# A change to a kernel

A Trainium2 kernel in raw Bass. Each change is traced through the code before it is run; then its result is given, and at the end why.

## The inputs

From the reference program:

~~~python
D_MODEL = 1024
BATCH = 1
SEQ = 1024
DEPTH = 1
CONV_CH = D_MODEL // 2
CONV_WIDTH = 31
DA_HEADS = 4
DA_HEAD_DIM = 64
DA_V_DIM = 2 * DA_HEAD_DIM
ATTN_W = DA_HEADS * DA_V_DIM
N_BRANCH = 2
COL_CONV = 2 * CONV_CH
COL_Q = DA_HEADS * 2 * DA_HEAD_DIM
COL_K = DA_HEADS * 2 * DA_HEAD_DIM
COL_V = ATTN_W
COL_GATE = N_BRANCH * D_MODEL
IN_COLS = COL_CONV + COL_Q + COL_K + COL_V + COL_GATE
N_GROUPS = 4
EXPERTS_PER_GROUP = 8
N_EXPERTS = N_GROUPS * EXPERTS_PER_GROUP
TOP_K_IN_GROUP = 2
D_EXPERT = D_MODEL // 2
Q_BLOCK = 128
ROW_BLOCK = 128
EPS = 1e-6
HEAD_DIM = 64
RWKV_HEADS = 4
RWKV_N = 64
RWKV_W = RWKV_HEADS * RWKV_N
RWKV_DECAY_RANK = 64
RWKV_AAA_RANK = 64
RWKV_GATE_RANK = 128
RWKV_LN_EPS = 64e-5
MLSTM_HEADS = 4
MLSTM_DV = 64
MLSTM_DK = 32
MLSTM_W = MLSTM_HEADS * MLSTM_DV
MLSTM_CONV = 4
MLSTM_CHUNK = 64
GATE_SOFTCAP = 15.0
SWA_Q_HEADS = 4
SWA_KV_HEADS = 2
SWA_WINDOW = 128
SWA_W = SWA_Q_HEADS * HEAD_DIM
SWA_KV_W = SWA_KV_HEADS * HEAD_DIM
FOX_HEADS = 4
def setup_inputs(seed=0):
    out = dict(first_inputs(seed))
    for name, value in second_inputs(seed + 1).items():
        if name != "x":
            out[name + "_2"] = value
    return out
def setup_inputs(seed=0):
    import zlib
    import numpy as np
    out = dict(_drawn_inputs(seed))
    spreads = {}
    factors = {'lambda_q1': 3.038,
     'b_router_group': 3.118,
     'b_router_expert': 3.335,
     'rwkv_w_up_2': 4.029,
     'rwkv_ln_b_2': 6.377,
     'mlstm_conv_b_2': 4.361,
     'mlstm_b_i_2': 8.0,
     'swa_sinks_2': 42.885,
     'ffn_conv_b_2': 5.223}
    for name, (base, spread) in spreads.items():
        noise = np.random.default_rng([zlib.crc32(name.encode()), seed]).standard_normal(out[name].shape)
        drawn = base * np.exp(spread * noise) if base else spread * noise
        out[name] = jnp.asarray(drawn.astype(out[name].dtype))
    for name, factor in factors.items():
        out[name] = (out[name] * factor).astype(out[name].dtype)
    return out
~~~

## The kernel

This version passes the check below. Parts that the changes do not touch are left out, as marked.

~~~python
import math
from contextlib import ExitStack
import numpy as np
import concourse.bass as bass
from concourse import mybir
F32 = mybir.dt.float32
F32R = mybir.dt.float32r
I32 = mybir.dt.int32
U32 = mybir.dt.uint32
ACT = mybir.ActivationFunctionType
ALU = mybir.AluOpType
AX = mybir.AxisListType.X
P = 128
S = 1024
D = 1024
NT = S // P
KT = D // P
HALF = 512
EPS = 1e-6
# ... lines 20 to 35 left out
DFF = 2816
FFT = DFF // P
# ... lines 38 to 96 left out
    def __init__(self, nc, A, out, ctx):
        self.nc, self.A, self.out, self.ctx = nc, A, out, ctx
        self.ps = ctx.enter_context(nc.psum_tensor("banks", [P, 8, HALF], F32))
        self.sems = []
        self.tables = {}
# ... lines 102 to 110 left out
    def sem(self, name):
        self.sems.append(self.nc.alloc_semaphore(name))
        return self.sems[-1]
# ... lines 114 to 117 left out
    def sb(self, scope, name, shape, dt=F32, side=None):
        return scope.enter_context(self.nc.sbuf_tensor(name, shape, dt, side=side))
    @staticmethod
    def fetch_rows(sp, first, weight, *landed):
        for b in range(2):
            sp.dma_start(first[:, b, :], weight[0][b * P:(b + 1) * P, 0:HALF]).then_inc(landed[b % len(landed)], 16)
    def dram(self, name, shape, dt=F32):
        return self.nc.dram_tensor(name, shape, dt).ap()
# ... lines 126 to 129 left out
        tile, row, _ = self.vplaces[name]
# ... lines 131 to 134 left out
    nc, A = K.nc, K.A
    tiles = vector_places()[1]
    x_landed = [K.sem(f"x_landed{h}") for h in range(2)]
    zeroed, landed, const_landed = K.sem("rows_zeroed"), K.sem("rows_landed"), K.sem("const_landed")
    turned, lam_landed, lam_dot, lam_exp = K.sem("rows_turned"), K.sem("lam_landed"), K.sem("lam_dot"), K.sem("lam_exp")
    squared, meaned, rooted = K.sem("n1_squared"), K.sem("n1_meaned"), K.sem("n1_rooted")
    loads = 0
    with ExitStack() as scope, nc.Block() as block:
        rows = K.sb(scope, "vector_rows", [P, tiles, P])
# ... lines 144 to 147 left out
        junk = K.sb(scope, "n1_junk", [P, D])
        ss = K.row_squares
# ... lines 150 to 170 left out
        def _(pe):
            pe.wait_ge(const_landed, 16)
            pe.wait_ge(landed, 16 * len(sources))
            for t in range(tiles):
                mm = nc.tensor.transpose(K.ps[:, 0, t * P:(t + 1) * P], rows[:, t, :], K.const("ident"))
            mm.then_inc(turned, 1)
# ... lines 177 to 213 left out
def norm_and_turn(K, tag, x, gain, hi, lo, room, landed=None, keep=None):
    nc = K.nc
    squared, meaned, rooted, rated, begun = (K.sem(f"{tag}_{n}") for n in ("squared", "meaned", "rooted", "rated", "begun"))
    scaled, turned, gained, rounded = (K.sem(f"{tag}_{n}") for n in ("scaled", "turned", "gained", "rounded"))
    with ExitStack() as scope, nc.Block() as block:
        junk = None if landed is None else K.sb(scope, f"{tag}_junk", [P, D])
        ss = K.row_squares
        rstd = K.sb(scope, f"{tag}_rstd", [P, NT])
        xn = K.sb(scope, f"{tag}_xn", [P, 2, D])
# ... lines 223 to 226 left out
            def _(sp):
                sp.dma_start(keep.rearrange("(t p) d -> p t d", p=P), x[:]).then_inc(x_kept, 16)
                sp.wait_ge(x_kept, 16)
# ... lines 230 to 259 left out
            def times_gain(t, b):
                dve.wait_ge(turned, t + 3)
                nc.vector.tensor_tensor(whole[:, b], K.ps[:, 2 * b:2 * b + 2, :].rearrange("p c (k n) -> p (c k) n", n=P),
                                        gain.unsqueeze(2).to_broadcast([P, KT, P]), ALU.mult).then_inc(gained, 1)
            def rest(t, b):
                tokens = bass.ds(t * P, P)
                dve.wait_ge(rounded, t + 1)
                nc.vector.tensor_tensor(lo[:, :, tokens], whole[:, b], hi[:, :, tokens].bitcast(F32), ALU.subtract)
                dve.drain()
# ... lines 269 to 294 left out
    def __init__(self, K, tag, x, rstd, gain, hi, lo, whole, xn):
        self.K, self.x, self.rstd, self.gain, self.hi, self.lo, self.xn = K, x, rstd, gain, hi, lo, xn
        self.whole = whole.rearrange("p b (k n) -> p b k n", k=KT)
        self.scaled, self.turned, self.gained, self.rounded, self.parted = (K.sem(f"{tag}_{n}") for n in
            ("scaled", "turned", "gained", "rounded", "parted"))
# ... lines 300 to 315 left out
    def times_gain(self, dve, t):
        b = t % 2
        dve.wait_ge(self.turned, t + 1)
        self.K.nc.vector.tensor_tensor(self.whole[:, b], self.K.ps[:, 4 + 2 * b:6 + 2 * b, :].rearrange("p c (k n) -> p (c k) n", n=P),
                                       self.gain.unsqueeze(2).to_broadcast([P, KT, P]), ALU.mult).then_inc(self.gained, 1)
    def rest(self, dve, t):
        tokens = slice(t * P, (t + 1) * P)
        dve.wait_ge(self.rounded, t + 1)
        self.K.nc.vector.tensor_tensor(self.lo[:, :, tokens], self.whole[:, t % 2], self.hi[:, :, tokens].bitcast(F32),
                                       ALU.subtract).then_inc(self.parted, 1)
        dve.drain()
# ... lines 327 to 343 left out
    def first_units(self, pe, split, banks, w_hi, w_lo, projected, halves=True):
        mm = self.K.nc.tensor.matmul
# ... lines 346 to 370 left out
        self.y, self.junk, self.weights, self.dest, self.results, self.keep = y, junk, weights, dest, results, keep
        self.SLOTS = y.shape[1]
        self.gathered = [K.sem(f"{tag}_gathered{t}") for t in range(NT)]
        self.added, self.squared, self.meaned, self.rooted, self.rated = (K.sem(f"{tag}_{n}") for n in
            ("added", "squared", "meaned", "rooted", "rated"))
        self.x_kept = K.sem(f"{tag}_x_kept")
# ... lines 377 to 388 left out
    def square(self, act, q):
        for t in (2 * q, 2 * q + 1):
            act.wait_ge(self.added, t + 1)
            self.K.nc.scalar.activation(self.junk, self.x[:, t, :], ACT.Square, accum_out=self.rstd[:, t:t + 1])
            act.drain()
        act.sem_inc(self.squared, 1)
    def root(self, act, q):
        pair = self.rstd[:, 2 * q:2 * q + 2]
        act.wait_ge(self.meaned, q + 1)
        self.K.nc.scalar.activation(pair, pair, ACT.Sqrt).then_inc(self.rooted, 1)
# ... lines 399 to 459 left out
def project_columns(K, tag, weight, h_hi, h_lo, units, slabs, norm, w, gates=None, stores=None, beside=None):
# ... lines 461 to 465 left out
    landed = [K.sem(f"{tag}_landed{b}") for b in range(2)]
    rounded, split, projected, chunked, kept, gates_kept = (K.sem(f"{tag}_{n}") for n in
        ("rounded", "split", "projected", "chunked", "kept", "gates_kept"))
    SLOTS = 4
    stored = [K.sem(f"{tag}_stored{b}") for b in range(SLOTS)] if stores else []
    with ExitStack() as scope, nc.Block() as block:
        w_hi = K.sb(scope, f"{tag}_w_hi", [P, 2, KT * P], F32R)
        w_lo = K.sb(scope, f"{tag}_w_lo", [P, 2, KT * P], F32R)
# ... lines 474 to 625 left out
    A_UNITS, SLABS, B_UNITS, SLOTS = 2 * CT, 3, 2 * KT, 4
# ... lines 627 to 635 left out
    landed = [K.sem(f"p_landed{b}") for b in range(2)]
    stored = [K.sem(f"p_stored{b}") for b in range(SLOTS)]
    rounded, split, projected, chunked, kept, gated, convolved = (K.sem(f"p_{n}") for n in
        ("rounded", "split", "projected", "chunked", "kept", "gated", "convolved"))
# ... lines 640 to 655 left out
        w_hi = K.sb(scope, "p_w_hi", [P, 2, KT * P], F32R)
        w_lo = K.sb(scope, "p_w_lo", [P, 2, KT * P], F32R)
        stage = K.sb(scope, "p_stage", [P, SLOTS, HALF])
        c_rstd = K.sb(scope, "cn_rstd", [P, S])
        ss = K.sb(scope, "qk_ss", [P, NT, GROUPS_QK])
        rstd = K.sb(scope, "qk_rstd", [P, NT, GROUPS_QK])
# ... lines 662 to 809 left out
        def _(pool):
            for n in range(CHUNKS_BEFORE + B_UNITS):
                pool.wait_ge(rounded, n + 1)
                nc.gpsimd.tensor_tensor(w_lo[:, n % 2, 0:size(n)], w[:, n % 2, 0:size(n)], w_hi[:, n % 2, 0:size(n)].bitcast(F32),
                                        ALU.subtract).then_inc(split, 1)
# ... lines 815 to 833 left out
            def times_gain(t):
                dve.wait_ge(q_turned, t + 1)
                tt(x[:, :, t * P:(t + 1) * P], K.ps[:, 4 + 2 * (t % 2):6 + 2 * (t % 2), :].rearrange("p c (k n) -> p (c k) n", n=P),
                   K.qk_gain[:].unsqueeze(2).to_broadcast([P, 2 * HEADS, P]), ALU.mult).then_inc(q_kept, 1)
# ... lines 838 to 877 left out
def group_norm_and_turn(K, tag, src, groups, gain, dst, gate=None):
# ... lines 879 to 881 left out
    squared, summed, meaned, rooted, scaled, turned, kept = (K.sem(f"{tag}_{n}") for n in
        ("squared", "summed", "meaned", "rooted", "scaled", "turned", "kept"))
    with ExitStack() as scope, nc.Block() as block:
        sq = K.sb(scope, f"{tag}_sq", [P, 2, width])
        ss = K.sb(scope, f"{tag}_ss", [P, NT, groups])
        rstd = K.sb(scope, f"{tag}_rstd", [P, NT, groups])
        xn = K.sb(scope, f"{tag}_xn", [P, 2, width])
# ... lines 889 to 947 left out
def soft_attention(K, tag, q_tiles, k_tiles, values, v_col, dv, o, paired, exps_room, turned_room, decay=None):
    nc = K.nc
    pairs = q_tiles.shape[1]
# ... lines 951 to 969 left out
        low = K.sb(scope, f"{tag}_low", [P, 2, NT])
# ... lines 971 to 1152 left out
            def fill(dst, value):
                ones = K.const("ones")[0:HD, 0:1].to_broadcast([HD, S])
                for n in range(4):
                    nc.vector.tensor_scalar(dst[other(n % 2), n, :], ones, value, None, ALU.mult)
# ... lines 1157 to 1182 left out
    nc, A = K.nc, K.A
# ... lines 1184 to 1188 left out
    landed = [K.sem(f"m_landed{b}") for b in range(2)]
# ... lines 1190 to 1192 left out
     o_split) = (K.sem(f"m_{n}") for n in ("rounded", "split", "projected", "gated", "conv_rounded", "conv_split", "squared", "summed",
                                           "meaned", "rooted", "scaled", "turned", "gained", "o_rounded", "o_split"))
    with ExitStack() as scope, nc.Block() as block:
        w_hi = K.sb(scope, "m_w_hi", [P, 2, CT * P], F32R)
        w_lo = K.sb(scope, "m_w_lo", [P, 2, CT * P], F32R)
# ... lines 1198 to 1201 left out
        ss = K.sb(scope, "m_ss", [P, NT, HEADS])
        rstd = K.sb(scope, "m_rstd", [P, NT, HEADS])
# ... lines 1204 to 1249 left out
            def fill(n):
                act.wait_ge(landed[n % 2], 16 * (n // 2) + 16)
                nc.scalar.activation(w_hi[:, n % 2, :], w[:, n % 2, :], ACT.Copy).then_inc(rounded, 1)
# ... lines 1253 to 1271 left out
        def _(pool):
            for n in range(2 * C):
                pool.wait_ge(rounded, n + 1)
                nc.gpsimd.tensor_tensor(w_lo[:, n % 2, :], w[:, n % 2, :], w_hi[:, n % 2, :].bitcast(F32), ALU.subtract).then_inc(split, 1)
# ... lines 1276 to 1299 left out
            def rest(t):
                dve.wait_ge(o_rounded, t + 1)
                tt(o_lo[:, :, t * P:(t + 1) * P], whole[:, t % 2].rearrange("p (k n) -> p k n", n=P), o_hi[:, :, t * P:(t + 1) * P].bitcast(F32), ALU.subtract).then_inc(o_split, 1)
# ... lines 1303 to 1329 left out
    nc, A = K.nc, K.A
    NL = GROUPS + EXPERTS
    landed, slab_landed = [K.sem(f"wo_landed{b}") for b in range(2)], [K.sem(f"wo_slab_landed{b}") for b in range(2)]
    x_landed, rounded, split, slab_rounded, slab_split, chunked, projected = (K.sem(f"wo_{n}") for n in
        ("x_landed", "rounded", "split", "slab_rounded", "slab_split", "chunked", "projected"))
    added, squared, meaned, rooted, scaled, turned, kept, routed, biased = (K.sem(f"r_{n}") for n in
        ("added", "squared", "meaned", "rooted", "scaled", "turned", "kept", "routed", "biased"))
    r_landed = K.sem("r_landed")
    stored = [K.sem(f"r_stored{b}") for b in range(2)]
    with ExitStack() as scope, nc.Block() as block:
        w, v = K.sb(scope, "wo_w", [P, 2, HALF]), K.sb(scope, "wo_v", [P, 2, HALF])
        def raw(k):
            return first[:, k, :] if k < 2 else w[:, k % 2, :]
        w_hi, w_lo = (K.sb(scope, f"wo_w_{part}", [P, 2, HALF], F32R) for part in ("hi", "lo"))
# ... lines 1344 to 1472 left out
            def add(t):
                dve.wait_ge(projected, NT + t)
                tt(x[:, t, HALF:D], x[:, t, HALF:D], K.ps[:, t % 2, :], ALU.add).then_inc(added, 1)
# ... lines 1476 to 1503 left out
    def __init__(self, K, scope):
        self.K = K
        self.ring = K.sb(scope, "e_ring", [P, self.SLOTS, D])
        self.landed = [K.sem(f"e_landed{s}") for s in range(self.SLOTS)]
        self.x = K.sb(scope, "e_x", [P, 2, D])
        self.gathered = [K.sem(f"e_gathered{b}") for b in range(2)]
# ... lines 1510 to 1528 left out
        def _(dve):
            nc.vector.memset(nothing[:], 0.0).then_inc(zeroed, 1)
        @block.sync
        def _(sp):
            sp.wait_ge(zeroed, 1)
            width = nothing.shape[1]
            sp.dma_start(results[sure * P:ROWS].rearrange("(p b) (c d) -> p (b c) d", p=P, d=width),
                         nothing[:].unsqueeze(1).to_broadcast([P, (BLOCKS - sure) * D // width, width])).then_inc(cleared, 16)
# ... lines 1537 to 1667 left out
        def _(pool):
            pool.wait_ge(indexed, 1)
            for b in range(2):
                pool.indirect_dma_start(experts.x[:, b, :], None, expert_rows, bass.IndirectOffsetOnAxis(ap=index[:, b:b + 1], axis=0)) \
                    .then_inc(experts.gathered[b], 16)
# ... lines 1673 to 1703 left out
def run_experts(K, rows, index, expert_of_block, pairs, results, experts, cleared, z_first):
    nc, A = K.nc, K.A
    SLOTS, PARTS, LEAD = ExpertWeights.SLOTS, 8, 4
# ... lines 1707 to 1713 left out
    with ExitStack() as scope, nc.Block() as block:
# ... lines 1715 to 1751 left out
            def load(name, block, i, b, j):
                n, slot, _ = stream(i, b, j)
                e = experts.expert(sp, expert_of_block, block)
                experts.load(sp, name, e, range(slot, slot + 4), n + 1, w_split)
# ... lines 1756 to 1841 left out
        def _(act):
# ... lines 1843 to 1847 left out
            def round_step(i, b, j):
                n, slot, part = stream(i, b, j)
# ... lines 1850 to 1902 left out
            for b in range(2):
                act.wait_ge(stored[b], used * 16 + 16)
                act.sem_inc(ended, 1)
        @block.vector
        def _(dve):
            tt = nc.vector.tensor_tensor
            def split_w(n, slot, part):
                dve.wait_ge(w_rounded, n + 1)
                tt(w_lo[:, part, :], experts.ring[:, slot, :], w_hi[:, part, :].bitcast(F32), ALU.subtract).then_inc(w_split, 1)
            def split_x(n, b):
                dve.wait_ge(x_rounded, n + 1)
                tt(xT_lo[:, b], x_banks, xT_hi[:, b].bitcast(F32), ALU.subtract).then_inc(x_kept, 1)
# ... lines 1915 to 1919 left out
            def split_mid(blocks):
                dve.wait_ge(mid_rounded, blocks)
                tt(midT_lo[:].rearrange("p k n -> p (k n)"), mid_bank, midT_hi[:].rearrange("p k n -> p (k n)").bitcast(F32),
                   ALU.subtract).then_inc(mid_kept, 1)
# ... lines 1924 to 1933 left out
            dve.sem_inc(w_split, SLOTS + LEAD)
# ... lines 1935 to 1941 left out
            with dve.Fori(0, BLOCKS // 2) as i:
                with dve.If(i < used):
                    step(i, 0)
                with dve.If(i + 1 < used):
                    step(i, 1)
            for j in range(4):
                if j == 1:
                    gate_up(used * 2, tail(used, 0)[0])
# ... lines 1950 to 2013 stand in the diff
            for t in range(NT):
                sp.wait_ge(added, t + 1)
                sp.dma_start(out[t * P:(t + 1) * P, :], x[:, t, :]).then_inc(stored, 16)
            if not squares:
                sp.wait_ge(stored, 16 * NT)
        @block.tensor
        def _(pe):
            mm = nc.tensor.matmul
            def product(t, b, first, last):
                bank, tokens = K.ps[:, t, :], slice(t * P, (t + 1) * P)
                mm(bank, s_hi[:, b, tokens], w_hi[:, b, :], start=first, stop=False)
                mm(bank, s_hi[:, b, tokens], w_lo[:, b, :], start=False, stop=False)
                return mm(bank, s_lo[:, b, tokens], w_hi[:, b, :], start=False, stop=last)
            def chunk(q, b, s, first=False, last=False):
                pe.wait_ge(split, q * 4 + (2 * b + 6))
                for t in range(NT):
                    if first and s:
                        pe.wait_ge(kept, t + 1)
                    done = product(t, b, first, last)
                    if t == NT - 1:
                        done.then_inc(chunked, 1)
                    elif last:
                        done.then_inc(projected, 1)
            pe.sem_inc(chunked, 2)
# ... lines 2038 to 2046 left out
            with pe.Fori(pairs + 1, LAST - 1) as q:
                for b in range(2):
                    chunk(q, b, 1)
            pe.wait_ge(split, LAST * 4 + 8)
            for t in range(NT):
                for b in range(4):
                    done = product(t, b, False, b == 3)
                done.then_inc(projected, 1)
        @block.scalar
# ... lines 2056 to 2065 stand in the diff
            def row_square(t):
                act.wait_ge(added, t + 1)
                if t:
# ... lines 2069 to 2082 stand in the diff
                if t == NT - 1:
                    act.wait_ge(chunked, depth + 2)
                else:
                    act.wait_ge(projected, t + 1)
                half_square(0, t)
            fill(pairs, 1, 1)
            with act.Fori(1, pairs - 1) as i:
# ... lines 2090 to 2096 stand in the diff
                act.wait_ge(projected, NT + t)
                half_square(1, t)
                act.wait_ge(meaned, t + 1)
                nc.scalar.activation(rstd[:, t:t + 1], rstd[:, t:t + 1], ACT.Sqrt).then_inc(rooted, 1)
                if squares and t:
                    row_square(t - 1)
            if squares:
                row_square(NT - 1)
                act.wait_ge(row_squared, NT)
        @block.vector
        def _(dve):
            tt = nc.vector.tensor_tensor
            def rest(q, b, slot, raw, c):
# ... lines 2110 to 2123 stand in the diff
            rest(pairs, 0, 0, w[:, 0, :], 0)
            dve.wait_ge(gain_landed, 16)
            for t in range(NT):
                times_gain(0, t)
            rest(pairs, 1, 1, w[:, 1, :], 1)
            with dve.Fori(1, pairs - 1) as i:
                for b in range(2):
                    rest(i + pairs, b, b, w[:, b, :], i * 2 + b)
            for b in range(2):
                rest(LAST, b, 2 + b, w[:, b, :], depth - 2 + b)
            nc.vector.tensor_scalar(ss[:, 0, :], ss[:, 0, :], 1.0 / D, EPS, ALU.mult, ALU.add)
            dve.wait_ge(x_landed, 16)
            dve.drain()
            for t in range(NT):
                times_gain(1, t)
                nc.vector.scalar_tensor_tensor(rstd[:, t:t + 1], ss[:, 1, t:t + 1], 1.0 / D, ss[:, 0, t:t + 1], ALU.mult, ALU.add) \
                    .then_inc(meaned, 1)
                dve.wait_ge(rooted, t + 1)
                nc.vector.reciprocal(rstd[:, t:t + 1], rstd[:, t:t + 1])
                dve.drain()
# ... lines 2144 to 2149 stand in the diff
    KH, NH, RING = KT // 2, NT // 2, 5
    LAST = FFT - 1
    order = [(0, 1), (0, 2), (1, 1), (1, 2), (0, 5), (0, 6), (0, 7), (0, 3), (1, 5), (0, 4), (1, 6), (1, 3), (1, 7)] \
        + [step for j in range(2, FFT) for step in ((j, 1), (j - 1, 4), (j, 5), (j, 6), (j, 2), (j, 3), (j, 7))] + [(LAST, 4)]
    at = {step: n for n, step in enumerate(order)}
    landed = [K.sem(f"u_landed{b}") for b in range(2)]
    scaled, turned, gained, own_rounded, own_parted, lowered, chained, crossed, sum_rounded, sum_parted = (K.sem(f"u_{n}") for n in
        ("scaled", "turned", "gained", "own_rounded", "own_parted", "lowered", "chained", "crossed", "sum_rounded", "sum_parted"))
    meaned, rooted, rated = (K.sem(f"u_{n}") for n in ("meaned", "rooted", "rated"))
    summed, rounded, split, made, copied, x_taken, b_taken, c_taken, d_taken, kept, filtered, gelued, done, stored, fetched = (
        K.sem(f"u_{n}") for n in ("summed", "rounded", "split", "made", "copied", "x_taken", "b_taken", "c_taken", "d_taken",
                                  "kept", "filtered", "gelued", "done", "stored", "fetched"))
    ss = K.row_squares
    gain = K.vec("norm_ffn_pre_2", 0, KT)
    with ExitStack() as scope, nc.Block() as block:
        own_hi, own_lo = (K.sb(scope, f"u_own_{part}", [P, 3, KH, HALF], F32R) for part in ("hi", "lo"))
        w = K.sb(scope, "u_w", [P, 2, 2, KT, P])
        w_hi, w_lo = (K.sb(scope, f"u_w_{part}", [P, RING, KH, P], F32R) for part in ("hi", "lo"))
# ... lines 2168 to 2173 left out
        w_sums = [w_sum[:], flat[:, 5 * S:7 * S].rearrange("p (m k n) -> p m k n", m=4, k=KH)]
# ... lines 2175 to 2181 left out
        def bank(j, m):
            return K.ps[:, 4 * (j % 2) + BANK[m], :]
        def left(j, m):
# ... lines 2185 to 2197 left out
        def _(sp):
            def load(j):
                for up_half in range(2):
                    cols = columns(j)
                    sp.dma_start(w[:, j % 2, up_half], w_up[:, :, up_half * DFF + cols.start:up_half * DFF + cols.stop]).then_inc(landed[j % 2], 16)
            def store(j):
                sp.wait_ge(done, j + 1)
                sp.dma_start(rows[columns(j), :], c).then_inc(stored, 16)
            def fetch(b):
                sp.wait_ge(b_taken, FFT - 1 + b)
                sp.dma_start(first[:, b, :], A["ffn_w_down_2"][0][b * P:(b + 1) * P, 0:HALF]).then_inc(fetched, 16)
# ... lines 2209 to 2223 left out
        def _(pe):
# ... lines 2225 to 2233 left out
            def right(part, m, k, q):
# ... lines 2235 to 2240 left out
            def product(j, m, q=None):
# ... lines 2242 to 2257 left out
                out, opens = bank(j, m), m in (1, 7, 5, 6)
# ... lines 2259 to 2285 left out
        def _(pool):
            tt = nc.gpsimd.tensor_tensor
            def lower(u):
                low = slice(0, KH)
# ... lines 2290 to 2292 left out
            def chain(u):
                t, low, high = NH + u, slice(0, KH), slice(KH, KT)
# ... lines 2295 to 2320 left out
        def _(act):
            def fill(n):
# ... lines 2323 to 2336 left out
            def round_own(t):
                act.wait_ge(gained, t + 1)
                if t < NH:
                    out, src = own_hi[:, 0:2, :, t * P:(t + 1) * P], tile_of(t).rearrange("p (h k) n -> p h k n", h=2)
# ... lines 2341 to 2396 left out
            def fill(n):
                if n >= len(order):
                    return
                dve.wait_ge(rounded, n + 1)
                tt(w_lo[:, n % RING], left(*order[n]), w_hi[:, n % RING].bitcast(F32), ALU.subtract).then_inc(split, 1)
            def times_gain(t):
                b = t % 2
                dve.wait_ge(turned, t + 1)
                tt(tile_of(t), K.ps[:, 4 + 2 * b:6 + 2 * b, :].rearrange("p c (k n) -> p (c k) n", n=P),
                   gain.unsqueeze(2).to_broadcast([P, KT, P]), ALU.mult).then_inc(gained, 1)
# ... lines 2407 to 2502 left out
class MixerGates:
# ... lines 2504 to 2513 left out
    def on_sync_first(self, sp):
        Z, R, A = self.Z, self.R, self.K.A
# ... lines 2516 to 2536 left out
    def on_vector(self, dve, m):
# ... lines 2538 to 2540 left out
        CAP, DK = 15.0, 32
# ... lines 2542 to 3142 left out
def rwkv_chunks(K, zm, W, scratch, y, band_rows, out):
    nc = K.nc
    H, N = 4, 64
# ... lines 3146 to 3314 left out
            def root(t):
                act.wait_ge(varied, t + 1)
                nc.scalar.activation(var[:, t % 2], var[:, t % 2], ACT.Sqrt).then_inc(rooted, 1)
# ... lines 3318 to 3423 left out
def first_block(K, x, weights, dest, z_scope):
# ... lines 3425 to 3427 left out
    with ExitStack() as outer:
        nothing, cleared = K.sb(outer, "nothing", [P, 256]), K.sem("e_cleared")
        with ExitStack() as right:
            with ExitStack() as inner:
# ... lines 3432 to 3445 left out
                first = x[:, NT - 1, :].rearrange("p (b n) -> p b n", b=2)
# ... lines 3447 to 3459 left out
def mixers(K, x, combining, h_hi, h_lo, z_first, h_scope, y_scope):
    nc = K.nc
    both = ("hi", "lo")
    R = {name: K.dram(name, (RW, S)) for name in ("fox_q", "fox_k", "swa_q", "swa_k", "mlstm_o")}
# ... lines 3464 to 3470 left out
    with ExitStack() as scope:
        sb = lambda name, shape: K.sb(scope, name, shape)
        gates = sb("z_gates", [P, 3, S])
        Z = {"mlstm": sb("z_mlstm", [P, 2, 3 + S]), "gates": gates[0:4]}
        K.tables["rwkv_consts"] = sb("rwkv_table", [P, K.A["rwkv_consts"].shape[1]])
        with ExitStack() as inner:
            z, zm = K.sb(inner, "z_rwkv", [P, 8, 1 + S]), x
            Z["rwkv"] = z
            W = {"kk": K.sb(inner, "rwkv_kk", [P, 2, S]), "whole": K.sb(inner, "rwkv_whole", [P, 2, S // CHUNK])}
# ... lines 3480 to 3488 left out
            yT = K.sb(y_scope, "yT", [P, KT, S], side="right")
# ... lines 3490 to 3500 left out
        values = Z["values"]
# ... lines 3502 to 3520 left out
def build(nc, A, out):
    with ExitStack() as ctx:
        K = Kernel(nc, A, out, ctx)
        K.place_vectors()
        x_kept, x_mixed = K.dram("x_kept", (S, D)), K.dram("x_mixed", (S, D))
        h_scope, y_scope = ctx.enter_context(ExitStack()), ctx.enter_context(ExitStack())
        with ExitStack() as scope:
# ... lines 3528 to 3532 left out
            h_hi, h_lo = (K.sb(h_scope, f"h2_{part}", [P, KT, S], F32R, side="right") for part in ("hi", "lo"))
            yT = mixers(K, x, (weights, dest, results, x_kept), h_hi, h_lo, z_first, h_scope, y_scope)
        with ExitStack() as scope:
            xn, first = K.sb(scope, "u_xn", [P, 2, S]), K.sb(scope, "u_first", [P, 2, HALF])
            f_rows = K.dram("ffn_rows", (DFF, S))
            with ExitStack() as inner:
# ... lines 3539 to 3552 stand in the diff
        "norm_mix_pre_2", "norm_mix_post_2", "norm_ffn_pre_2", "norm_ffn_post_2", "rwkv_mu_2", "rwkv_w0_2", "rwkv_w_up_2",
        "rwkv_a0_2", "rwkv_a_up_2", "rwkv_g_up_2", "rwkv_k_k_2", "rwkv_k_a_2", "rwkv_r_k_2", "rwkv_ln_w_2", "rwkv_ln_b_2",
        "mlstm_conv_w_2", "mlstm_conv_b_2", "mlstm_b_i_2", "mlstm_b_f_2", "mlstm_norm_2", "swa_sinks_2", "fox_b_f_2", "rel_bias_2",
        "ffn_w_up_2", "ffn_conv_w_2", "ffn_conv_b_2", "ffn_w_down_2"]
def kernel(**inputs):
# ... lines 3558 to 3563 left out
    for name, a in given.items():
        arrays[f"in_{name}_dram"] = a
        A[name] = nc.dram_tensor(f"in_{name}_dram", a.shape, mybir.dt.from_np(a.dtype), kind="ExternalInput").ap()
# ... lines 3567 to 3570 left out
~~~

## The check

Each version is built for the chip and then run in the instruction-level simulator with its race detector on. The run must end, and the outputs must be finite and agree with the reference within bounds. A version can fail by a data race, a semaphore race, a deadlock, NaN or inf, wrong values, a read of memory that it has not written, or a refusal by the build. The simulator fills memory that was never written with NaN and refuses most reads of bytes that still belong to an earlier tile.

## Change 1, to the kernel above

~~~diff
--- before.py
+++ after.py
@@ -1950,64 +1950,42 @@
                 if j == 2:
                     split_mid(used * 2)
                 split_w(*tail(used, j))
-def project_and_add(K, tag, srcT, depth, weight, gain_row, x, y, src, out, squares=False, first=None, rows=None, head=None):
+def project_and_add(K, tag, srcT, depth, weight, gain_row, x, y, src, out, squares=False, aside=None):
     nc = K.nc
     landed = [K.sem(f"{tag}_landed{b}") for b in range(2)]
     gain_landed, x_landed, stored = K.sem(f"{tag}_gain_landed"), K.sem(f"{tag}_x_landed"), K.sem(f"{tag}_stored")
     rounded, split, chunked, projected, squared, kept, meaned, rooted, added, row_squared = (K.sem(f"{tag}_{n}") for n in
         ("rounded", "split", "chunked", "projected", "squared", "kept", "meaned", "rooted", "added", "row_squared"))
     pairs = depth // 2
-    row_landed = [K.sem(f"{tag}_row_landed{b}") for b in range(2)] if rows is not None else None
-    own = 16 if first is None else 0
     ahead = min(NT // 2 + 2, pairs - 1)
     LAST = 2 * pairs - 1
     with ExitStack() as scope, nc.Block() as block:
         w = K.sb(scope, f"{tag}_w", [P, 2, HALF])
-        opening = w if first is None else first
         w_hi, w_lo = (K.sb(scope, f"{tag}_w_{part}", [P, 4, HALF], F32R) for part in ("hi", "lo"))
         s_hi, s_lo = (K.sb(scope, f"{tag}_s_{part}", [P, 4, S], F32R) for part in ("hi", "lo"))
         gain = K.sb(scope, f"{tag}_gain", [P, D])
         junk = K.sb(scope, f"{tag}_junk", [P, D])
         ss = K.sb(scope, f"{tag}_ss", [P, 2, NT])
         rstd = K.sb(scope, f"{tag}_rstd", [P, NT])
-        def source(c):
-            return head[:, c, :] if head is not None and isinstance(c, int) and c < 2 else srcT[:, c, :]
+        if aside is not None:
+            @block.gpsimd
+            def _(pool):
+                aside.on_gpsimd(pool)
         @block.sync
         def _(sp):
             def load(q, b, s, c):
                 row = sp.snap(c * P)
                 sp.wait_ge(split, q * 4 + (2 * b + 1))
                 sp.dma_start(w[:, b, :], weight[0][bass.ds(row, P), s * HALF:(s + 1) * HALF]).then_inc(landed[b], 16)
-            def load_rows(i):
+            K.fetch_rows(sp, w, weight, *landed)
+            with sp.Fori(1, pairs) as i:
                 for b in range(2):
-                    c = 2 * i + b
-                    if i >= 2:
-                        sp.wait_ge(row_landed[b], 16 * (i - 1))
-                    sp.dma_start(srcT[:, c, :], rows[c * P:(c + 1) * P, :]).then_inc(row_landed[b], 16)
-            if first is None:
-                K.fetch_rows(sp, w, weight, *landed)
-            if rows is None:
-                with sp.Fori(1, pairs) as i:
-                    for b in range(2):
-                        load(i, b, 0, i * 2 + b)
-            else:
-                for i in range(1, pairs):
-                    for b in range(2):
-                        sp.wait_ge(split, 4 * i + 2 * b + 1)
-                        sp.dma_start(w[:, b, :], weight[0][(2 * i + b) * P:(2 * i + b + 1) * P, 0:HALF]).then_inc(landed[b], 16)
-                    if i == 1:
-                        load_rows(1)
-                    if i + 1 < pairs:
-                        load_rows(i + 1)
+                    load(i, b, 0, i * 2 + b)
             sp.dma_start(gain[:], gain_row.to_broadcast([P, D])).then_inc(gain_landed, 16)
-            if first is None:
-                sp.dma_start(x[:], src.rearrange("(t p) d -> p t d", p=P)).then_inc(x_landed, 16)
+            sp.dma_start(x[:], src.rearrange("(t p) d -> p t d", p=P)).then_inc(x_landed, 16)
             with sp.Fori(0, ahead) as i:
                 for b in range(2):
                     load(i + pairs, b, 1, i * 2 + b)
-            if first is not None:
-                sp.wait_ge(split, (pairs + NT // 2 - 1) * 4 + 8)
-                sp.dma_start(x[:], src.rearrange("(t p) d -> p t d", p=P)).then_inc(x_landed, 16)
             with sp.Fori(ahead, pairs) as i:
                 for b in range(2):
                     load(i + pairs, b, 1, i * 2 + b)
@@ -2056,10 +2034,10 @@
         def _(act):
             copy = lambda out, a: nc.scalar.activation(out, a, ACT.Copy).then_inc(rounded, 1)
             def fill(q, b, c):
-                act.wait_ge(landed[b], q * 16 + own)
+                act.wait_ge(landed[b], q * 16 + 16)
                 act.wait_ge(chunked, q * 2 + (b + 1))
                 copy(w_hi[:, b, :], w[:, b, :])
-                copy(s_hi[:, b, :], source(c))
+                copy(s_hi[:, b, :], srcT[:, c, :])
             def half_square(s, t):
                 act.drain()
                 nc.scalar.activation(junk[:, 0:HALF], K.ps[:, t, :], ACT.Square, accum_out=ss[:, s, t:t + 1]).then_inc(squared, 1)
@@ -2069,14 +2047,11 @@
                     act.wait_ge(row_squared, t)
                 nc.scalar.activation(junk[:], x[:, t, :], ACT.Square, accum_out=K.row_squares[:, t:t + 1]).then_inc(row_squared, 1)
             for b in range(2):
-                if first is None:
-                    act.wait_ge(landed[b], 16)
-                copy(w_hi[:, b, :], opening[:, b, :])
-                copy(s_hi[:, b, :], source(b))
+                act.wait_ge(landed[b], 16)
+                copy(w_hi[:, b, :], w[:, b, :])
+                copy(s_hi[:, b, :], srcT[:, b, :])
             with act.Fori(1, pairs) as i:
                 for b in range(2):
-                    if rows is not None:
-                        act.wait_ge(row_landed[b], i * 16)
                     fill(i, b, i * 2 + b)
             fill(pairs, 0, 0)
             for t in range(NT):
@@ -2090,7 +2065,7 @@
                 for b in range(2):
                     fill(i + pairs, b, i * 2 + b)
             for b in range(2):
-                act.wait_ge(landed[b], LAST * 16 + own)
+                act.wait_ge(landed[b], LAST * 16 + 16)
                 copy(w_hi[:, 2 + b, :], w[:, b, :])
                 copy(s_hi[:, 2 + b, :], srcT[:, depth - 2 + b, :])
             for t in range(NT):
@@ -2110,14 +2085,14 @@
                 dve.wait_ge(rounded, q * 4 + (2 * b + 1))
                 tt(w_lo[:, slot, :], raw, w_hi[:, slot, :].bitcast(F32), ALU.subtract).then_inc(split, 1)
                 dve.wait_ge(rounded, q * 4 + (2 * b + 2))
-                tt(s_lo[:, slot, :], source(c), s_hi[:, slot, :].bitcast(F32), ALU.subtract).then_inc(split, 1)
+                tt(s_lo[:, slot, :], srcT[:, c, :], s_hi[:, slot, :].bitcast(F32), ALU.subtract).then_inc(split, 1)
             def times_gain(s, t):
                 cols = slice(s * HALF, (s + 1) * HALF)
                 dve.wait_ge(squared, s * NT + t + 1)
                 tt(y[:, t, cols], K.ps[:, t, :], gain[:, cols], ALU.mult).then_inc(kept, 1)
             dve.sem_inc(split, 4)
             for b in range(2):
-                rest(0, b, b, opening[:, b, :], b)
+                rest(0, b, b, w[:, b, :], b)
             with dve.Fori(1, pairs) as i:
                 for b in range(2):
                     rest(i, b, b, w[:, b, :], i * 2 + b)
@@ -2144,6 +2119,260 @@
                 nc.vector.scalar_tensor_tensor(x[:, t, :], y[:, t, :], rstd[:, t:t + 1], x[:, t, :], ALU.mult, ALU.add) \
                     .then_inc(added, 1)
     return stored
+class DownSums:
+    def __init__(self, K, scope, sums):
+        self.K, self.sums = K, sums
+        self.landed, self.stored = [K.sem(f"t_landed{b}") for b in range(2)], K.sem("t_stored")
+        self.raw, self.out = K.sb(scope, "t_raw", [P, 2, 2, D]), K.sb(scope, "t_out", [P, 4, HALF])
+    def on_gpsimd(self, pool):
+        K, tt, out = self.K, self.K.nc.gpsimd.tensor_tensor, self.out
+        weight = K.A["ffn_w_down_2"][0].rearrange("(h k p) n -> p h k n", h=2, p=P)
+        target = self.sums.rearrange("m (k p) n -> p k m n", p=P)
+        def load(k):
+            pool.dma_start(self.raw[:, k % 2], weight[:, :, k, :]).then_inc(self.landed[k % 2], 16)
+        load(0)
+        for k in range(FFT // 2):
+            if k + 1 < FFT // 2:
+                load(k + 1)
+            pool.wait_ge(self.landed[k % 2], 16 * (k // 2 + 1))
+            (b11, b12), (b21, b22) = ([self.raw[:, k % 2, h, c * HALF:(c + 1) * HALF] for c in range(2)] for h in range(2))
+            if k:
+                pool.wait_ge(self.stored, 16 * k)
+            tt(out[:, 0], b12, b11, ALU.subtract)
+            tt(out[:, 2], b22, b12, ALU.subtract)
+            pool.drain()
+            tt(out[:, 1], b22, out[:, 0], ALU.subtract)
+            pool.drain()
+            tt(out[:, 3], b21, out[:, 1], ALU.subtract)
+            pool.drain()
+            pool.dma_start(target[:, k], out[:]).then_inc(self.stored, 16)
+        pool.wait_ge(self.stored, 16 * (FFT // 2))
+def ffn_down(K, f, head, rows, first, sums, y, src, out):
+    nc, A = K.nc, K.A
+    weight, gain_row = A["ffn_w_down_2"][0], A["norm_ffn_post_2"]
+    DEPTH, SLOTS, H = FFT // 2, 4, NT // 2
+    PRODUCTS = (1, 2, 5, 6, 7, 3, 4)
+    steps = [(i, k) for i in range(7) for k in range(DEPTH)]
+    LAST = len(steps) - 1
+    landed, row_landed = ([K.sem(f"fd_{n}{b}") for b in range(SLOTS)] for n in ("landed", "row_landed"))
+    x_landed = [K.sem(f"fd_x_landed{h}") for h in range(2)]
+    gain_landed, stored = K.sem("fd_gain_landed"), K.sem("fd_stored")
+    formed, rounded, split, chunked, ended, copied, c11_kept, u_made, v_made, c22_made, c12_made, c21_made, gained, squared, meaned, rooted, added = (
+        K.sem(f"fd_{n}") for n in ("formed", "rounded", "split", "chunked", "ended", "copied", "c11_kept", "u_made", "v_made", "c22_made",
+                                   "c12_made", "c21_made", "gained", "squared", "meaned", "rooted", "added"))
+    with ExitStack() as scope, nc.Block() as block:
+        w = K.sb(scope, "fd_w", [P, SLOTS, HALF])
+        w_hi, w_lo, s_hi, s_lo = (K.sb(scope, f"fd_{n}", [P, SLOTS, HALF], F32R) for n in ("w_hi", "w_lo", "s_hi", "s_lo"))
+        gain = K.sb(scope, "fd_gain", [P, D])
+        junk = K.sb(scope, "fd_junk", [P, HALF])
+        ss = K.sb(scope, "fd_ss", [P, 2, NT])
+        rstd = K.sb(scope, "fd_rstd", [P, NT])
+        left, right = slice(0, HALF), slice(HALF, D)
+        def block_of(depth, tokens, k):
+            c = depth * DEPTH + k
+            return (head if c < 2 else f)[:, c, tokens * HALF:(tokens + 1) * HALF]
+        def operand(i, k):
+            depth, tokens = {1: (0, 0), 2: (1, 0), 5: (0, 1), 6: (0, 0), 7: (0, 1), 3: (1, 0), 4: (1, 1)}[PRODUCTS[i]]
+            return block_of(depth, tokens, k)
+        def raw(n):
+            return first[:, n, :] if n < 2 else w[:, n % SLOTS, :]
+        def weight_rows(i, k):
+            m = PRODUCTS[i]
+            low, high = slice(k * P, (k + 1) * P), slice((DEPTH + k) * P, (DEPTH + k + 1) * P)
+            return {1: weight[low, left], 2: weight[high, left], 3: weight[high, right]}[m] if m <= 3 else sums[{5: 0, 6: 1, 7: 2, 4: 3}[m], low, :]
+        def bank(i, t):
+            return K.ps[:, (H if PRODUCTS[i] in (5, 3) else 0) + t, :]
+        def x_tile(t):
+            at = 2 + 2 * (t % H)
+            return f[:, at:at + 2, right if t < H else left]
+        def wait_end(eng, i, t):
+            if t == H - 1 and i < 6:
+                eng.wait_ge(chunked, DEPTH * (i + 1))
+            else:
+                eng.wait_ge(ended, (H - 1) * i + t + 1)
+        @block.sync
+        def _(sp):
+            def load(n):
+                i, k = steps[n]
+                if n >= SLOTS + 2:
+                    sp.wait_ge(split, 2 * (n - SLOTS) + 1)
+                sp.dma_start(w[:, n % SLOTS, :], weight_rows(i, k)).then_inc(landed[n % SLOTS], 16)
+            def load_rows(c):
+                before = (c - 2) // SLOTS
+                if before:
+                    sp.wait_ge(row_landed[c % SLOTS], 16 * before)
+                sp.dma_start(f[:, c, :], rows[c * P:(c + 1) * P, :]).then_inc(row_landed[c % SLOTS], 16)
+            def load_x(h):
+                for t in range(h * H, (h + 1) * H):
+                    sp.dma_start(x_tile(t), src[t * P:(t + 1) * P, :].rearrange("p (h n) -> p h n", h=2)).then_inc(x_landed[h], 16)
+            for n in range(2, 6):
+                load_rows(n)
+                load(n)
+            for n in range(6, LAST + 1):
+                load(n)
+                if n < FFT:
+                    load_rows(n)
+                if n == FFT:
+                    sp.dma_start(gain[:], gain_row.to_broadcast([P, D])).then_inc(gain_landed, 16)
+                if n == 5 * DEPTH + SLOTS + 1:
+                    sp.wait_ge(split, 2 * 5 * DEPTH)
+                    load_x(0)
+            sp.wait_ge(formed, 4 * DEPTH)
+            load_x(1)
+            for t in range(NT):
+                sp.wait_ge(added, t + 1)
+                sp.dma_start(out[t * P:(t + 1) * P, :].rearrange("p (h n) -> p h n", h=2), x_tile(t)).then_inc(stored, 16)
+            sp.wait_ge(stored, 16 * NT)
+        @block.tensor
+        def _(pe):
+            mm = nc.tensor.matmul
+            def product(n, t, opens, closes):
+                i, b, tokens = steps[n][0], n % SLOTS, slice(t * P, (t + 1) * P)
+                mm(bank(i, t), s_hi[:, b, tokens], w_hi[:, b, :], start=opens, stop=False, skip_group_check=True)
+                mm(bank(i, t), s_hi[:, b, tokens], w_lo[:, b, :], start=False, stop=False, skip_group_check=True)
+                return mm(bank(i, t), s_lo[:, b, tokens], w_hi[:, b, :], start=False, stop=closes, skip_group_check=True)
+            for n in range(LAST + 1 - SLOTS):
+                i, k = steps[n]
+                m = PRODUCTS[i]
+                pe.wait_ge(split, 2 * n + 2)
+                for t in range(H):
+                    if k == 0 and m != 1 and m != 5:
+                        taken = {2: copied, 6: c11_kept, 7: u_made, 3: v_made, 4: c22_made}[m]
+                        pe.wait_ge(taken, t + 1)
+                    done = product(n, t, k == 0 and m in (1, 5, 6, 7), k == DEPTH - 1)
+                    if t == H - 1:
+                        done.then_inc(chunked, 1)
+                    elif k == DEPTH - 1:
+                        done.then_inc(ended, 1)
+            pe.wait_ge(split, 2 * LAST + 2)
+            for t in range(H):
+                for n in range(LAST + 1 - SLOTS, LAST + 1):
+                    done = product(n, t, False, n == LAST)
+                done.then_inc(ended, 1)
+        @block.scalar
+        def _(act):
+            def fill(n):
+                i, k = steps[n]
+                b = n % SLOTS
+                if n >= SLOTS:
+                    act.wait_ge(chunked, n - SLOTS + 1)
+                if n >= 2:
+                    act.wait_ge(landed[b], 16 * ((n - 2) // SLOTS + 1))
+                nc.scalar.activation(w_hi[:, b, :], raw(n), ACT.Copy).then_inc(rounded, 1)
+                if 2 <= n < FFT:
+                    act.wait_ge(row_landed[n % SLOTS], 16 * ((n - 2) // SLOTS + 1))
+                if 2 <= i <= 5:
+                    act.wait_ge(formed, n - 2 * DEPTH + 1)
+                nc.scalar.activation(s_hi[:, b, :], operand(i, k), ACT.Copy).then_inc(rounded, 1)
+            def square(c, t, values):
+                nc.scalar.activation(junk[:], values, ACT.Square, accum_out=ss[:, c, t:t + 1])
+                act.drain()
+                act.sem_inc(squared, 1)
+            def root(t, n=1):
+                act.wait_ge(meaned, 1 if t < H else t - H + 2)
+                nc.scalar.activation(rstd[:, t:t + n], rstd[:, t:t + n], ACT.Sqrt).then_inc(rooted, 1)
+            for n in range(LAST + 1):
+                fill(n)
+                if n == DEPTH - 1 + SLOTS - 1:
+                    for t in range(H):
+                        wait_end(act, 0, t)
+                        nc.scalar.activation(y[:, t, right], bank(0, t), ACT.Copy).then_inc(copied, 1)
+                if n == 2 * DEPTH - 1 + SLOTS:
+                    for t in range(H):
+                        wait_end(act, 1, t)
+                        square(0, t, bank(1, t))
+                if n == 5 * DEPTH - 1 + SLOTS + 2:
+                    for t in range(H):
+                        act.wait_ge(c22_made, t + 1)
+                        square(1, H + t, y[:, H + t, right])
+                if n == 6 * DEPTH - 1 + SLOTS + 2:
+                    for t in range(H):
+                        act.wait_ge(c12_made, t + 1)
+                        square(1, t, y[:, t, right])
+            root(0, H)
+            for t in range(H, NT):
+                act.wait_ge(c21_made, t - H + 1)
+                square(0, t, y[:, t, left])
+                root(t)
+        @block.vector
+        def _(dve):
+            tt, stt = nc.vector.tensor_tensor, nc.vector.scalar_tensor_tensor
+            def form(n):
+                if n > LAST or not 2 <= steps[n][0] <= 5:
+                    return
+                i, k = steps[n]
+                a11, a12, a21, a22 = block_of(0, 0, k), block_of(1, 0, k), block_of(0, 1, k), block_of(1, 1, k)
+                out, one, other, op = {5: (a21, a21, a22, ALU.add), 6: (a11, a21, a11, ALU.subtract),
+                                       7: (a21, a22, a11, ALU.subtract), 3: (a12, a12, a11, ALU.subtract)}[PRODUCTS[i]]
+                dve.drain()
+                tt(out, one, other, op).then_inc(formed, 1)
+            def rest(n):
+                i, k = steps[n]
+                b = n % SLOTS
+                dve.wait_ge(rounded, 2 * n + 1)
+                tt(w_lo[:, b, :], raw(n), w_hi[:, b, :].bitcast(F32), ALU.subtract).then_inc(split, 1)
+                dve.wait_ge(rounded, 2 * n + 2)
+                tt(s_lo[:, b, :], operand(i, k), s_hi[:, b, :].bitcast(F32), ALU.subtract).then_inc(split, 1)
+            def times_gain(t, half, squares):
+                dve.wait_ge(squared, squares)
+                tt(y[:, t, half], y[:, t, half], gain[:, half], ALU.mult)
+            def add(t):
+                at = x_tile(t)
+                dve.wait_ge(rooted, 1 if t < H else t - H + 2)
+                nc.vector.reciprocal(rstd[:, t:t + 1], rstd[:, t:t + 1])
+                dve.drain()
+                stt(at, y[:, t, :].rearrange("p (h n) -> p h n", h=2), rstd[:, t:t + 1], at, ALU.mult, ALU.add).then_inc(added, 1)
+            for n in range(LAST + 1):
+                form(n + 1)
+                rest(n)
+                if n == 2 * DEPTH - 1 + SLOTS:
+                    dve.wait_ge(gain_landed, 16)
+                    for t in range(H):
+                        dve.wait_ge(squared, t + 1)
+                        tt(y[:, t, left], bank(1, t), gain[:, left], ALU.mult).then_inc(c11_kept, 1)
+                if n == 4 * DEPTH - 1 + SLOTS - 1:
+                    dve.wait_ge(copied, H)
+                    for t in range(H):
+                        wait_end(dve, 3, t)
+                        tt(y[:, H + t, left], bank(3, t), y[:, t, right], ALU.add).then_inc(u_made, 1)
+                if n == 4 * DEPTH - 1 + SLOTS + 1:
+                    dve.drain()
+                    for t in range(H):
+                        tt(y[:, H + t, right], bank(2, t), y[:, H + t, left], ALU.add).then_inc(v_made, 1)
+                if n == 5 * DEPTH - 1 + SLOTS:
+                    dve.drain()
+                    for t in range(H):
+                        wait_end(dve, 4, t)
+                        tt(y[:, H + t, right], bank(4, t), y[:, H + t, right], ALU.add).then_inc(c22_made, 1)
+                if n == 5 * DEPTH - 1 + SLOTS + 4:
+                    for t in range(H):
+                        times_gain(H + t, right, H + t + 1)
+                    nc.vector.tensor_scalar(ss[:, 1, H:NT], ss[:, 1, H:NT], 1.0 / D, EPS, ALU.mult, ALU.add)
+                if n == 6 * DEPTH - 1 + SLOTS:
+                    dve.drain()
+                    for t in range(H):
+                        wait_end(dve, 5, t)
+                        tt(y[:, t, right], bank(5, t), y[:, H + t, left], ALU.add).then_inc(c12_made, 1)
+                if n == LAST - 2:
+                    dve.wait_ge(squared, 3 * H)
+                    tt(rstd[:, 0:H], ss[:, 0, 0:H], ss[:, 1, 0:H], ALU.add)
+                    dve.drain()
+                    nc.vector.tensor_scalar(rstd[:, 0:H], rstd[:, 0:H], 1.0 / D, EPS, ALU.mult, ALU.add).then_inc(meaned, 1)
+                    for t in range(H):
+                        times_gain(t, right, 3 * H)
+            dve.wait_ge(x_landed[0], 16 * H)
+            dve.drain()
+            for t in range(H):
+                add(t)
+            dve.wait_ge(x_landed[1], 16 * H)
+            for t in range(H, NT):
+                wait_end(dve, 6, t - H)
+                dve.drain()
+                tt(y[:, t, left], bank(6, t - H), y[:, t, left], ALU.add).then_inc(c21_made, 1)
+                dve.wait_ge(squared, 3 * H + t - H + 1)
+                stt(rstd[:, t:t + 1], ss[:, 0, t:t + 1], 1.0 / D, ss[:, 1, t:t + 1], ALU.mult, ALU.add).then_inc(meaned, 1)
+                times_gain(t, left, 3 * H + t - H + 1)
+                add(t)
 def ffn_up(K, x, sums, xn, first, rows, x_stored):
     nc, A = K.nc, K.A
     w_up = A["ffn_w_up_2"].rearrange("o (k p) n -> p (o k) n", p=P)
@@ -3539,14 +3768,15 @@
                 offset = -(-nc.sbuf_base // 32) * 32
                 room = K.sb(inner, "x_and_y", [P, 2 * NT, D])
                 y, x = room[:, 0:NT, :], room[:, NT:2 * NT, :]
-                mixed = project_and_add(K, "o2", yT, KT, A["w_out_2"], A["norm_mix_post_2"], x, y, src=x_kept,
-                                        out=x_mixed, squares=True)
+                w_sums = K.dram("down_sums", (4, DFF // 2, HALF))
+                with ExitStack() as aside:
+                    mixed = project_and_add(K, "o2", yT, KT, A["w_out_2"], A["norm_mix_post_2"], x, y, src=x_kept,
+                                            out=x_mixed, squares=True, aside=DownSums(K, aside, w_sums))
                 y_scope.close()
                 sums = nc.alloc_sbuf_tensor_at("u_sums", [P, NT // 2, 2, 2 * KT, P], F32R, offset=offset)
                 ffn_up(K, x, sums, xn, first, f_rows, mixed)
             f, y = K.sb(scope, "f", [P, FFT, S]), K.sb(scope, "fd_y", [P, NT, D])
-            project_and_add(K, "fd", f, FFT, A["ffn_w_down_2"], A["norm_ffn_post_2"], f[:, 0:NT, :], y, src=x_mixed, out=out,
-                            first=first, rows=f_rows, head=xn)
+            ffn_down(K, f, xn, f_rows, first, w_sums, y, x_mixed, out)
 _INS = ["x", "attn_norm_g", "w_in", "conv_dw_w", "conv_dw_b", "conv_ln_g", "conv_ln_b", "w_conv_out", "q_norm_g", "k_norm_g",
         "lambda_q1", "lambda_k1", "lambda_q2", "lambda_k2", "subln_g", "w_attn_out", "w_out", "ffn_norm_g", "w_router_group",
         "b_router_group", "w_router_expert", "b_router_expert", "w_gate_e", "w_up_e", "w_down_e", "w_in_2", "w_out_2",
~~~

### Trace

1. Hunks in order.
 - `project_and_add` loses `first`, `rows`, `head`, `own`, `row_landed` and `source`. It gains `aside`, run on GpSimd in the same block.
 - `DownSums` is new: `t_raw` [P,2,2,1024], `t_out` [P,4,512], semaphores `t_landed0/1` and `t_stored`, DRAM `down_sums` (4,1408,512).
 - `ffn_down` is new: 7 products × 11 depth steps, 4 operand slots, PSUM banks 0-7, in-place sums in `f` and `xn`, and residual tiles in `f` slots 2-9.
 - `build` allocates `down_sums`, opens `aside`, and calls `ffn_down` in place of the second `project_and_add`.

2. Does the remaining `project_and_add` call keep its waits? The "o2" call passed none of the removed arguments, so it already took `own = 16`, `opening = w` and `srcT[:, c, :]`. The `row_landed` waits belonged only to `rows`. Nothing changes for it.

3. Is there space?
 - Old "fd" phase: `f` 90112 + `fd_y` 32768 + `xn` 8192 + `first` 4096 + working set 61440 + 96 = 196704 B per partition.
 - New "o2" phase: room 65536 + `yT` 32768 + 8192 + 4096 + 61440 + 96 + (16384 + 8192) = 196704 B. This equals a peak that already fitted beside the same persistent tiles.
 - New "fd" phase: `fd_w` 8192, four F32R tiles 32768, gain 4096, junk 2048, about 47200 B in all, below 61536.
 - Semaphore count: +12 for "fd" and +3 for `DownSums`. The lines of `Kernel` that manage semaphores are left out, so the total cannot be formed.

4. `DownSums`, first trips.
 - k=0: loads 0 and 1 are issued, then `wait_ge(landed[0], 16)`.
 - k=1: load 2 overwrites `raw[:,0]`. The last reader at k=0, `tt(out[:, 3], b21, ...)`, is followed by `pool.drain()`. The wait is `landed[1]` ≥ 16.
 - k=10: `landed[0]` ≥ 96, six loads (0,2,..,10).
 - `out` is rewritten only after `stored` ≥ 16k. `out[:,0]`→`out[:,1]`→`out[:,3]` each have a drain between them, and a drain waits for an idle engine, as the Trainium skill's PSUM page says.
 - The final wait is 176 = 16·11. Operands are SBUF only, legal on GpSimd; DMA shapes [P,2,1024] and [P,4,512] match. `down_sums` has landed before the block closes.

5. Is the algebra right?
 - Weight sums: T1=B12−B11, T2=B22−T1, T3=B22−B12, and slot 3 = B21−T2 = −T4.
 - `form` writes S1=A21+A22 in a21, S2=S1−A11 in a11, a22−S2 = A11−A21 = S3 in a21, and A12−S2 = S4 in a12. `operand` picks (0,1),(0,0),(0,1),(1,0),(1,1) for 5,6,7,3,4, the matching places.
 - Banks 0-3: P1, then P2 adds: C11. P6 opens, P7 opens, then P4 adds onto P7. Banks 4-7: P5, then P3 adds.
 - U=P6+P1; V=P5+U; C22=P7+V; C12=(P5+P3)+U; C21=(P7−S·T4)+U. These are the Winograd results. Each bank has its own group, and one opener clears only its own bank.

6. Loads. For n=2..5 the slots are 2,3,0,1 with no wait. n=6 waits `split` ≥ 5, which is `rest(2)`'s first subtraction; its `rounded` wait also covers ScalarE's read. `fill(6)` waits `landed[2]` ≥ 32; the previous DMA had already landed. n=76 waits `split` ≥ 145. For rows, c=6 waits `row_landed[2]` ≥ 16, and `fill(n)` for n<22 waits the matching count with c = n. `raw(0)`, `raw(1)` come from `first`, fetched as rows 0-255, columns 0:512: B11.

7. Could `form` read unlanded or still needed data? `form(22)` runs at n=21, reading xn[0] and f[11]; `rest(11)` followed ScalarE's row wait. `form(32)` at n=31 needs f[21], covered by `rest(21)`. Overwrites: a11 by `form(33+k)` after product 1; a21 by `form(44+k)` after `rest(22+k)`; a12 by `form(55+k)` after product 2. ScalarE waits `formed` ≥ n−21, incremented one DVE trip earlier, with a drain before each form.

8. Slots. ScalarE waits `chunked` ≥ n−3; the last is 73, and PE increments it for steps 0..72, exactly 73. DVE writes the low slots after `rounded`, so it inherits this. The PE tail waits `split` ≥ 154 = 2·77.

9. End counts. Three `ended` per product for i=0..5 gives 18, plus four in the tail: 22. `wait_end(6, 3)` asks 18+3+1 = 22. For t=3, i=0 `chunked` ≥ 11 is step 10. These agree.

10. Does a circular wait form?
 - Step 11 needs `copied`; ScalarE gets there after `fill(13)`, needing only chunked 10.
 - Squares at 25 need chunked 22; step 33 needs `c11_kept`, from DVE at 25. DVE's gain load was issued at SP n=22.
 - `u_made` at DVE 46: `fill(46)` needs chunked 43, before step 44's wait.
 - `v_made` at 48 needs chunked 45, possible once U is made; step 55 waits it.
 - `c22_made` at 58 needs chunked 55; step 66 waits it, and ScalarE at 60 waits it too.
 - `c12_made` at 69 needs chunked 66; ScalarE consumes it at 71, DVE needs `squared` 12 at 74. No cycle appears.

11. PSUM sharing. At 25 ScalarE squares bank t, then DVE reads it after `squared` ≥ t+1 while ScalarE is at t+1. PE is in banks 4-7, and re-enters bank t only on `c11_kept` ≥ t+1. At 46 and 58 PE is gated per bank. At 69 DVE reads 4-7 while PE uses 0-3. In the tail DVE reads bank t after PE has moved to t+1. No shared bank is unordered.

12. Do residual tiles collide with live sums? `x_tile(0..3)` occupies f[2..9] right, which is S3; its last read is `rest(54)`, and SP waits `split` ≥ 110 = 2·55. Tiles 4-7 take the left halves, S2, last read by `form(65)`; SP waits `formed` ≥ 44, all forms. Products 3 and 4 use f[11..21], apart. Each `x_landed[h]` is waited at its whole 64.

13. Statistics. `squared` runs 4, 8, 12, then 13..16, matching every wait. ss[:,1,H:] gets 1/D and EPS once at n=62; the later `stt` adds ss0/D. For t<H the sum is scaled together. `meaned` 1..5 and `rooted` 1..5 match. y right, t<H, is squared before gain. Same-engine reads of `y` and `rstd` pass a drain or a cross-engine wait: `c21_made` → `squared`, then the drain in `add`. Each VectorE sum has one PSUM input, within the skill's limit of one.

14. Rounding: all products keep the hi/lo split in three terms, so the added sums cost only a few fp32 roundings.

15. Weighing: no fault was found in the printed lines. The riskiest new access is the residual DMA over the in-place sums, closed by `sp.wait_ge(split, 2 * 5 * DEPTH)` and `sp.wait_ge(formed, 4 * DEPTH)`. The remaining doubts are the unseen semaphore total and the rounding bound. A pass is expected.

Verdict before the run: it passes the check (chance of passing: 80 in 100).

### Result

The version passed the check. It also gave the right result on a Trainium2 chip.

## Why change 1 passed

A near version failed with a data race:

~~~text
PsumBankConflict: PSUM bank conflict (core 0): DVE READ(banks) and the earlier Activation READ(banks) both use PSUM bank 0, partitions 0-31, and nothing orders them: the earlier instruction is Activation instruction #2003 and engine DVE is only synchronized with Activation instructions through #2002.
Prior Instruction I-23069 : ACT Activation wait:S[fd_ended]>=4 out=[dt.float32@fd_junk_set:[[512, 128], [1, 512]], dt.float32@fd_ss_set:[[16, 128], [1, 1]]] in=[dt.float32@banks_set:[[4096, 128], [1, 512]], 0, 1, 0] func=ActivationFunctionType.Square 
[cut]
~~~

From that version to this one:

~~~diff
--- before.py
+++ after.py
@@ -2290,5 +2290,5 @@
                         act.wait_ge(c12_made, t + 1)
                         square(1, t, y[:, t, right])
-                    root(0, H)
+            root(0, H)
             for t in range(H, NT):
                 act.wait_ge(c21_made, t - H + 1)
@@ -2329,5 +2329,5 @@
                     dve.wait_ge(gain_landed, 16)
                     for t in range(H):
-                        wait_end(dve, 1, t)
+                        dve.wait_ge(squared, t + 1)
                         tt(y[:, t, left], bank(1, t), gain[:, left], ALU.mult).then_inc(c11_kept, 1)
                 if n == 4 * DEPTH - 1 + SLOTS - 1:
~~~

The easiest place to break was the hand-over of banks 0-3 at trip 25. Product 2 has ended there, ScalarE squares `bank(1, t)`, and VectorE multiplies the same bank by `gain`. The end of the matmuls permits both reads and does not order them against each other.

Here `dve.wait_ge(squared, t + 1)` orders them. `square` drains the engine before `act.sem_inc(squared, 1)`, so VectorE enters bank t only after ScalarE has left it. TensorE returns on `c11_kept`.

The near version had `wait_end(dve, 1, t)`. Its message names DVE READ against Activation READ on bank 0, with the Activation instruction waiting for `fd_ended` ≥ 4. That is `wait_end(act, 1, 0)`: 3·1 + 0 + 1. DVE was ordered only through #2002, one instruction short of #2003. The message states the rule, and the Trainium skill's PSUM page agrees: two engines on one bank and quadrant collide on trn2, reads included.

The moved `root(0, H)` removes a second fault (not run). At trip 71 ScalarE would wait for `meaned`, which VectorE gives at trip 74 (`LAST - 2`). But `rest(74)` needs `rounded` from ScalarE's `fill(74)`: a deadlock. After the loop, `root(0, H)` has no such cycle.

The trace in hindsight. The forecast was right. Step 11 decided it: it names VectorE's read after `squared` ≥ t+1 and TensorE's return on `c11_kept`.

Step 5 is false in one term, "C21=(P7−S·T4)+U". Product 4 takes `4: (1, 1)`, so the term is A22·T4. The layout it argues for is otherwise right.

Step 10 found no cycle, but never tested `root(0, H)` against `meaned` at trip 74; only its place after the loop keeps that safe. The recounted byte totals, semaphore counts and trips 13, 25, 46, 48, 58, 69, 71 and 74 hold.

Step 3 left the semaphore total open, on left-out lines, and step 14 judged rounding without a number. The pass settles both for this build and these inputs.

To carry over. When two engines both read one PSUM bank and quadrant after its matmuls end, check that one read waits for the other, not only for the matmuls. When a wait sits inside an unrolled loop, check that the trip which satisfies it needs nothing from the waiting engine's later trips.
